# A change to a kernel

A Trainium2 kernel in Tile. Each change is traced through the code before it is run; then its result is given, and at the end why.

## The inputs

From the reference program:

~~~python
D_MODEL = 2048
BATCH = 1
SEQ = 512
DEPTH = 1
HEAD_DIM = 128
N_HEADS = D_MODEL // HEAD_DIM
N_HEADS_A = N_HEADS // 2
N_HEADS_B = N_HEADS - N_HEADS_A
WIDTH_A = N_HEADS_A * HEAD_DIM
WIDTH_B = N_HEADS_B * HEAD_DIM
DIL_CONFIGS = ((128, 1), (512, 4), (2048, 16))
DIL_BLOCK = 128
NSA_KV_GROUPS = 2
NSA_HPG = N_HEADS_B // NSA_KV_GROUPS
KV_WIDTH_B = NSA_KV_GROUPS * HEAD_DIM
CMP_BLOCK = 32
CMP_STRIDE = 16
CMP_HIDDEN = 2 * HEAD_DIM
SEL_BLOCK = 64
SEL_TOP_N = 16
SEL_FORCED_LOCAL = 2
SEL_Q_CHUNK = 64
FORCE_BONUS = 1.0e3
WIN_SIZE = 512
WIN_BLOCK = 128
N_GATES = 3
FFN_HIDDEN = -(-(8 * D_MODEL) // (3 * 256)) * 256
RMS_EPS = 1e-6
NEG_INF = -1e30
COL_SIZES = (WIDTH_A, WIDTH_A, WIDTH_A,
             WIDTH_B,
             KV_WIDTH_B, KV_WIDTH_B,
             KV_WIDTH_B, KV_WIDTH_B,
             KV_WIDTH_B, KV_WIDTH_B,
             N_HEADS_B * N_GATES)
P_IN = sum(COL_SIZES)
kernel_name = "hybrid_dilated_nsa_swiglu_block"
def setup_inputs(seed: int = 0) -> dict:
    key = jax.random.key(seed)
    ks = jax.random.split(key, 20)
    f32 = jnp.float32
    nrm = lambda k, shape, fan_in: jax.random.normal(k, shape, f32) * (fan_in ** -0.5)
    gain = lambda k, shape: 1.0 + 0.02 * jax.random.normal(k, shape, f32)
    return {
        "x": jax.random.normal(ks[0], (BATCH, SEQ, D_MODEL), f32),
        "norm1_g": gain(ks[1], (DEPTH, D_MODEL)),
        "w_in": nrm(ks[2], (DEPTH, D_MODEL, P_IN), D_MODEL),
        "cmp_pe_k": 0.1 * jax.random.normal(ks[3], (DEPTH, CMP_BLOCK, HEAD_DIM), f32),
        "cmp_w1_k": nrm(ks[4], (DEPTH, CMP_BLOCK * HEAD_DIM, CMP_HIDDEN), CMP_BLOCK * HEAD_DIM),
        "cmp_w2_k": nrm(ks[5], (DEPTH, CMP_HIDDEN, HEAD_DIM), CMP_HIDDEN),
        "cmp_pe_v": 0.1 * jax.random.normal(ks[6], (DEPTH, CMP_BLOCK, HEAD_DIM), f32),
        "cmp_w1_v": nrm(ks[7], (DEPTH, CMP_BLOCK * HEAD_DIM, CMP_HIDDEN), CMP_BLOCK * HEAD_DIM),
        "cmp_w2_v": nrm(ks[8], (DEPTH, CMP_HIDDEN, HEAD_DIM), CMP_HIDDEN),
        "grp_norm_a": gain(ks[9], (DEPTH, WIDTH_A)),
        "grp_norm_b": gain(ks[10], (DEPTH, WIDTH_B)),
        "w_out": nrm(ks[11], (DEPTH, WIDTH_A + WIDTH_B, D_MODEL), WIDTH_A + WIDTH_B),
        "norm2_g": gain(ks[12], (DEPTH, D_MODEL)),
        "w_gate": nrm(ks[13], (DEPTH, D_MODEL, FFN_HIDDEN), D_MODEL),
        "w_up": nrm(ks[14], (DEPTH, D_MODEL, FFN_HIDDEN), D_MODEL),
        "w_down": nrm(ks[15], (DEPTH, FFN_HIDDEN, D_MODEL), FFN_HIDDEN),
        "final_g": gain(ks[16], (D_MODEL,)),
    }
def setup_inputs(seed=0):
    import zlib
    import numpy as np
    out = dict(_drawn_inputs(seed))
    spreads = {}
    factors = {'norm1_g': 2.71,
     'cmp_pe_k': 8.0,
     'grp_norm_a': 15.389,
     'grp_norm_b': 15.802,
     'norm2_g': 5.2,
     'final_g': 8.433,
     'cmp_pe_v': 3.109}
    for name, (base, spread) in spreads.items():
        noise = np.random.default_rng([zlib.crc32(name.encode()), seed]).standard_normal(out[name].shape)
        drawn = base * np.exp(spread * noise) if base else spread * noise
        out[name] = __import__('jax').numpy.asarray(drawn.astype(out[name].dtype))
    for name, factor in factors.items():
        out[name] = (out[name] * factor).astype(out[name].dtype)
    return out
~~~

## The kernel

This version passes the check below. Parts that the changes do not touch are left out, as marked.

~~~python
import math
from collections import deque
from contextlib import ExitStack
import numpy as np
import concourse.bass as bass
import concourse.tile as tile
from concourse import mybir
from concourse._compat import with_exitstack
F32 = mybir.dt.float32
F32R = mybir.dt.float32r
AF = mybir.ActivationFunctionType
OP = mybir.AluOpType
# ... lines 13 to 33 left out
K_AT = {"ks": (160, 1888), "kw": (672, 1184)}
K_FRONT = (0, 1728)
W1_AFTER = {"ks": ((0, 0), (0, 0)), "kw": ((0, 0), (0, 2)), "vs": ((1, 3), (1, 3)), "vw": ((1, 3), (1, 1))}
# ... lines 37 to 40 left out
def plan():
    p = [("c", u) for u in range(8)]
    n = 0
    for name in ("ks", "kw", "vs", "vw"):
# ... lines 45 to 49 left out
    for j in range(NH):
        for x, y in (("ks", "kw"), ("vs", "vw")) if j == 4 else ():
            p += pair_units(x, y, 1)
        if not j:
            p += [("in", x, 0, half) for half in range(2) for x in ("qb", "qa")]
        for x, y in (("qb", "qa"), ("ka", "va"))[not j:]:
# ... lines 56 to 63 left out
IN_OFF = {"ks": OFF_KS, "kw": OFF_KW, "vs": OFF_VS, "vw": OFF_VW, "qb": OFF_QB, "qa": OFF_QA,
          "ka": OFF_KA, "va": OFF_VA}
@with_exitstack
def block_kernel(ctx: ExitStack, tc: tile.TileContext, xt, wst, wdn, smalls, wg, w2c, bias, ident_in, out):
    nc = tc.nc
    ctx.enter_context(tc.manual_schedule())
    units = plan()
# ... lines 71 to 88 left out
    slot = {x: base.tile([128, KB * S + 64], F32R, name="a" + x) for x in "hl"}
# ... lines 90 to 101 left out
    def load_to(n):
        while state["dma"] < min(n, len(units)):
# ... lines 104 to 109 left out
            state["dma"] += 1
            if units[u][0] == "pair" and units[u][4] == 0:
                later(3 if pos["half"] else 0, lambda t=t, u=u: pool_e.dma_start(t[:, :MC], wst[u + 3][:, :MC], accum_op=OP.add))
            if units[u] == ("quad", 0, 1):
                pool_e.dma_start(t, wst[u + 1], accum_op=OP.add)
    turns = {}
    def turn(tag, n=2):
        turns[tag] = (turns.get(tag, -1) + 1) % n
        return f"{tag}{turns[tag]}"
    def bank(tag, name):
        return ps.tile([128, 512], F32, tag=turn(tag), name=name)
    def proj_block(name="pp"):
        return bank("proj", name)
    late = {}
    jobs = []
    todo_b = deque()
    lag = deque()
    def wsplit(even):
        return both(wp, 512, MH if even else WH, tag=turn("w", 5), name="w")
    class Job:
        def __init__(self, src, prep=None, post=None, load=None, dst=None, even=False, pieces=False):
            self.src, self.prep, self.post, self.load, self.dst, self.even = src, prep, post, load, dst, even
            self.pieces = pieces
        def first(self):
            if self.load:
                self.load()
            if self.prep:
                self.prep()
            self.h, self.l = self.dst() if self.dst else wsplit(self.even)
            for h, l, src, sign in self.parts():
                act.activation(h, src, AF.Copy, scale=sign)
        def parts(self):
            at = 0
            for src, sign in self.src() if self.pieces else [(self.src(), 1.0)]:
                c = slice(at, at + src.shape[-1])
                at = c.stop
                yield self.h[:, c], self.l[:, c], src, sign
        def second(self):
            for h, l, src, sign in self.parts():
                if sign < 0:
                    dve.scalar_tensor_tensor(l, src, -1.0, h.bitcast(F32), op0=OP.mult, op1=OP.subtract)
                else:
                    dve.tensor_tensor(l, src, h.bitcast(F32), op=OP.subtract)
            if self.post:
                self.post()
    class Twin:
        def __init__(self, subs, even=False):
            self.subs, self.even = subs, even
        def parts(self):
            for s, sub in enumerate(self.subs):
                c = slice(256 * s, 256 * s + 256)
                yield (self.h[:, c], self.l[:, c]) + sub
        def first(self):
            self.h, self.l = wsplit(self.even)
            for h, l, src, prep, post in self.parts():
                if prep:
                    prep()
                act.activation(h, src(), AF.Copy)
        def second(self):
            for h, l, src, prep, post in self.parts():
                dve.tensor_tensor(l, src(), h.bitcast(F32), op=OP.subtract)
                if post:
                    post()
    def half_of(u, k):
        return lambda: raws[u][:, 512 * k:512 * k + 512]
    PAIR = ("P1", "P5", "P2", "P6", "X", "P7", "P3", "Y", "P4")
    unit_of = {}
    AFTER_T = {72, 81, 87, 89, 92, 99, 102, 105, 113, 119, 121, 124, 131, 134, 137, 145, 151, 153, 156, 163, 166,
                 169, 177, 183, 185, 188, 195, 198, 201, 204, 209, 215, 218, 225, 230, 235, 243, 246, 250, 254, 257,
                 259, 262, 268, 275, 278, 282, 286, 289, 291, 294, 300, 307, 310, 314, 318, 321, 323, 326, 332, 339,
                 342}
    def pair_jobs(u):
        COLS = (slice(0, 512), slice(512, MC))
        def part(n, c):
            return lambda: raws[u + n][:, c]
        def add(n, m, c):
            dve.tensor_tensor(raws[u + n][:, c], raws[u + n][:, c], raws[u + m][:, c], op=OP.add)
        def after_p5(c):
            if c.stop == MC:
                for k in COLS:
# ... lines 190 to 196 stand in the diff
        def more(n):
            return lambda: load_to(u + n + 1)
        js = []
        for name in PAIR:
            if name in "XY":
                n = 2 * int(name == "Y")
                js.append(Job(lambda n=n: [(raws[u + n + i][:, MC:], 1.0 - n) for i in range(2)], even=True,
                              pieces=True, post=more(7 if n else 5)))
                continue
            n = {"P1": 1, "P5": 0, "P6": 0, "P2": 2, "P7": 1, "P4": 3, "P3": 2}[name]
            for c in COLS:
                post = {"P5": lambda c=c: after_p5(c), "P2": lambda c=c: after_p2(c)}.get(name)
                if c.stop == MC:
                    post = {"P7": more(6), "P4": more(8)}.get(name, post)
                js.append(Job(part(n, c), post=post, even=len(jobs) + len(js) in AFTER_T))
        return js
    for u, d in enumerate(units):
        if d[0] == "pair":
            if not d[4]:
                jobs += pair_jobs(u)
        elif d[0] not in ("quad", "dn"):
            if d == ("out", 0, 1):
                n_out = len(jobs)
            if d[0] == "w1" and units[u - 1][0] == "in" and W1_AFTER[units[u - 1][1]][units[u - 1][3]][0]:
                unit_of.update({len(jobs) - 1: u - 1, len(jobs): u - 1, len(jobs) + 1: u})
                jobs[-1:-1] = [Job(half_of(u, k), load=lambda u=u: load_to(u + 1), even=True) for k in range(2)]
                continue
            unit_of.update({len(jobs) + k: u for k in range(2)})
            for k in range(2):
                jobs.append(Job(half_of(u, k), load=lambda u=u: load_to(u + 1), even=True))
    k = n_out
    jobs[k + 1], jobs[k + 2] = jobs[k + 2], jobs[k + 1]
    def split_to(n):
        while state["split"] < min(n + 1, len(jobs)):
            i = state["split"]
            jobs[i].first()
            if i:
                jobs[i - 1].second()
            state["split"] += 1
            if state["split"] == state.get("total"):
                jobs[i].second()
    def mm3(o, wh, wl, mh, ml, start, stop):
        pe.matmul(o, wh, mh, start=start, stop=False)
        pe.matmul(o, wh, ml, start=False, stop=False)
        pe.matmul(o, wl, mh, start=False, stop=stop)
    def mm(o, wh, wl, mh, ml, start, stop):
        pe.matmul(o, wh, mh, start=start, stop=False, skip_group_check=True)
        pe.matmul(o, wh, ml, start=False, stop=False, skip_group_check=True)
        pe.matmul(o, wl, mh, start=False, stop=stop, skip_group_check=True)
    pos = {"half": 0}
    sooner = [False]
    side_hook = [lambda: None]
    def next_half():
        i = pos["half"]
        pos["half"] += 1
        split_to(i + (AHEAD[i] if i < len(AHEAD) else 4 if i >= len(jobs) - KB - 1 or sooner[0] else 3))
        if i in unit_of:
            load_to(unit_of[i] + LA)
        while lag and lag[0][0] <= i:
            lag.popleft()[1]()
        j = jobs[i]
        return j.h, j.l
    def later(n, f):
        i = len(lag)
        while i and lag[i - 1][0] > pos["half"] + n:
            i -= 1
        lag.insert(i, (pos["half"] + n, f))
    def flush():
        while lag:
            lag.popleft()[1]()
    def run_unit(subs):
        for k in range(0, len(subs), 4):
            h, l = next_half()
            for s in range(4):
                o, mh, ml, st, sp_ = subs[k + s]
                mm3(o, h[:, 128 * s:128 * s + 128], l[:, 128 * s:128 * s + 128], mh, ml, st, sp_)
                if s % 2:
                    side_hook[0]()
    class Rsqrt:
        def __init__(self, cols, width, eps=None):
# ... lines 277 to 313 left out
    def split_act(i, src, gain, n=0):
# ... lines 315 to 318 left out
        if n:
            later(n, low)
        else:
            low()
    attn = ExitStack()
    ap_ = attn.enter_context(tc.tile_pool(name="attn", bufs=1))
    AREAS = {"T2": (32, 0), "T3": (0, 0), "T4": (0, 32)}
    def area(tag, dtype=F32R):
        front, behind = AREAS[tag]
        n = 2 * M * 256
        return ap_.tile([128, front + n + behind], dtype, tag=tag, name=tag)[:, front:front + n]
# ... lines 330 to 362 left out
    for k in range(KB):
        x = xc.pop(k)
        split_act(k, x, sm[:, SM_G1 + k:SM_G1 + k + 1])
        later(0 if k < KB - 1 else -1, lambda k=k, x=x: square(k, x))
# ... lines 367 to 417 left out
    def mix_load(i):
# ... lines 419 to 422 left out
        if i == 4:
            t = late["pool"].tile([128, 2 * S + 64], F32, tag="qa", name="mxy")
# ... lines 425 to 429 left out
            x, y = (ap_.tile([128, S], F32, tag="slots", name="mx") if p is ap_ else
                    cp.tile([128, S], F32, tag="ku", name="mx", bufs=3) for p in ((ap_, cp) if i % 2 else (cp, cp)))
# ... lines 432 to 437 left out
    def raw_load():
        for n, tag in enumerate(("ka", "va")):
# ... lines 440 to 453 left out
    def mix_parts(i):
# ... lines 455 to 476 left out
        def lows():
# ... lines 478 to 482 left out
        return [scale, sums, highs, lows] if i < 4 else [scale_x, scale_y, diff, sums, highs, lows]
# ... lines 484 to 558 left out
        p2 = ps.tile([128, 512], F32, tag="misc", name="pcmp")
        if s == 0:
            for hb in range(2):
                pe.matmul(p2[:, :64], w2[:, hb, :], h[:, hb, 0, :], start=(hb == 0), stop=(hb == 1))
            dve.tensor_copy(kc, p2[:, :64])
        else:
            for g in range(2):
                for hb in range(2):
                    pe.matmul(p2[:96, 128 * g:128 * g + 128], h[:, hb, g, :, :],
                              w2[:, 2 + hb, :], start=(hb == 0), stop=(hb == 1))
            for g in range(2):
                v = et_h[:, 7 + 3 * g, :]
                act.activation(v[:96], p2[:96, 128 * g:128 * g + 128], AF.Copy)
                dve.tensor_tensor(v[32:64], p2[32:64, 128 * g:128 * g + 128], v[32:64].bitcast(F32), op=OP.subtract)
    comp = [compressed(0), compressed(1)]
    def in_unit(p, half, between=0):
        subs = [(p, ah[:, 8 * half + k, :], al[:, 8 * half + k, :], half == 0 and k == 0,
                 half == 1 and k == 7) for k in range(8)]
        run_unit(subs[:4])
        compression(between)
        run_unit(subs[4:])
    n1 = [0]
    def compression(n):
        for _ in range(n):
            w1_unit(n1[0])
            n1[0] += 1
            if n1[0] in (10, 12):
                next(comp[0], None)
    def kvq(tag):
        return ap_ if tag[1] in "sw" else late["pool"]
    def pair_unit(x, y, at=None, late_fill=False):
        a, b = proj_block(), proj_block()
        if late_fill:
            later(0, lambda: dve.memset(b[:, HI], 0.0))
        else:
            dve.memset(b[:, HI], 0.0)
        place_of = {"P1": (a, LO), "P2": (a, LO), "P3": (a, HI),
                    "P6": (b, LO), "P7": (b, LO), "P4": (b, LO), "P5": (b, HI)}
        operand = {"P1": "B11", "P2": "B21", "P3": "B22", "P4": "T4", "P5": "T1", "P6": "T2", "P7": "T3"}
        s = ap_.tile([128, 2, 256], F32, tag="slots", name="slots")
        def add(o, p, q):
            dve.tensor_tensor(o, p, q, op=OP.add)
        for name in PAIR:
            if name in "XY":
                h, l = next_half()
                now_in[0] = 0
                p = a if name == "X" else b
                for k in range(2):
                    c = slice(128 * k, 128 * k + 128)
                    mm(p, h[:, c], l[:, c], ah[:, 2 * M + k, :], al[:, 2 * M + k, :], False, False)
                    side_hook[0](0.5)
                continue
            p, c = place_of[name]
            th, tl = mixed[operand[name]]
            for part in (range(4), range(4, M)):
                h, l = next_half()
                now_in[0] = 1
                for n, k in enumerate(part):
                    w = slice(128 * n, 128 * n + 128)
                    mm(p[:, c], h[:, w], l[:, w], th[:, k, :], tl[:, k, :], name == "P1" and k == 0,
                       name in ("P3", "P4") and k == M - 1)
                if part.stop < M:
                    side_hook[0](1)
            if name == "P1":
                act.activation(s[:, 0, :], a[:, LO], AF.Copy)
            elif name == "P5":
                act.activation(b[:, LO], s[:, 0, :], AF.Copy)
                act.activation(s[:, 1, :], b[:, HI], AF.Copy)
            elif name == "P6":
                add(s[:, 0, :], s[:, 1, :], b[:, LO])
            elif name == "P7":
                add(b[:, HI], s[:, 1, :], b[:, LO])
            elif name == "P3":
                later(0, lambda: (add(a[:, HI], a[:, HI], s[:, 0, :]), x(a)))
            elif name == "P4":
                now_in[0] = 0
                y(b)
            if at:
                at(name)
            if name != "P4":
# ... lines 639 to 644 stand in the diff
        else:
            f()
    def evac(p, tag, scale=None, keep=False):
        t = tmp(0 if tag in ("qb", "ks") else 1)
        if scale is None:
            dve.tensor_tensor(t, p, r1, op=OP.mult)
        else:
            dve.scalar_tensor_tensor(t, p, scale, r1, op0=OP.mult, op1=OP.mult)
        if tag == "ks":
            kv["all"] = ap_.tile([128, KALL], F32R, tag="kall", name="kall")
        if tag in ("ks", "kw"):
            h, l = (kv["all"][:, at:at + S] for at in K_AT[tag])
        else:
            h, l = both(kvq(tag), S, MH if tag[0] == "k" else WH, tag=tag, name=tag)
        split = [(h, l, t)]
        if tag == "kw":
            split.append(tuple(kv["all"][:, at:at + 128] for at in K_FRONT) + (t[:, :128],))
# ... lines 662 to 668 stand in the diff
        behind(highs)
        return (h, l, t) if keep else (h, l)
    def evac_v(p, n, sign=1.0):
        t = tmp(n)
        dve.scalar_tensor_tensor(t, p, sign, r1, op0=OP.mult, op1=OP.mult)
        return t
    def v_turn(t, tag, v):
        p = ps.tile([128, 512], F32, tag="misc", name="pv")
        for b in range(4):
            pe.transpose(p[:, 128 * b:128 * b + 128], t[:, 128 * b:128 * b + 128], ident)
        h, l = both(kvq(tag), S, WH, tag=tag, name=tag)
        act.activation(h, p, AF.Copy)
        def low():
            dve.tensor_tensor(l, p, h.bitcast(F32), op=OP.subtract)
            v.x = h, l
        cur["after"].append(low)
    SCALE = -1.0 / math.sqrt(HD)
    biases = {}
    def load_bias(i):
        b = late["pool"].tile([128, 512], F32, tag=f"bias{i // 8}", name="bias")
        sp.dma_start(b, bias[i])
        biases[i] = b
    class Att:
        def __init__(self, kind, q, k, v, bias_t, gate, o, first, last, done=None):
            self.kind, self.q, self.k, self.v, self.bias = kind, q, k, v, bias_t
            self.gate, self.o, self.first, self.last, self.done = gate, o, first, last, done
            self.e = {}
            self.over = False
            self.rows = []
            self.begin = now[0] + {"sel": 2, "dil": 3.5}.get(kind, 1.5)
            self.s_steps = ([lambda: self.s([3])] + [lambda t=t: self.joint(t) for t in (2, 1, 0)] if kind == "sel" else
                            [lambda: self.s([3]), lambda: self.s([2]),
                             lambda: self.s([1, 0] if kind == "dil" else [1])])
            self.t_steps = [self.cmp_t, self.cmp_pv] if kind == "cmp" else [
                lambda: self.t([3]), lambda: (self.t([2]), self.t([1, 0])), self.pv]
        def scaled(self, rows, tiles=(), n=0):
            def f():
                if f in self.rows:
                    self.rows.remove(f)
                    rows()
            f.tiles = tiles
            self.rows.append(f)
            later(now_in[0] + n, f)
        def scale_rows(self, e, den, t, guard):
            if guard:
                dve.tensor_scalar(den, den, 1e-30, None, op0=OP.max)
            dve.reciprocal(den, den)
            if self.gate is None:
                dve.tensor_scalar(e, e, den, None, op0=OP.mult)
            else:
                dve.tensor_scalar(e, e, den, gates[:, t, self.gate:self.gate + 1], op0=OP.mult, op1=OP.mult)
        def room(self, t):
            n = (512, 384, 384)[3 - t]
            e = late["pool"].tile([128, n], F32, tag=f"e{t}", name="e")
            o = 0
            for u in (t, 0) if t == 1 else (t,):
                if u not in self.e:
                    self.e[u] = e[:, o:o + 128 * (u + 1)]
                o += 128 * (u + 1)
        def soft(self, todo, then=None):
            for a, p, t, st in todo:
                if a.kind == "cmp":
                    n = 8 * t + 7
                    dve.tensor_tensor_reduce(a.e[:, t, :n], p[:, :n], biases[a.bias][:, 415 - 128 * t:512:16], 1.0, 1e29,
                                             OP.add, OP.min, st[0])
                else:
                    dve.tensor_tensor_reduce(a.e[t], p, biases[a.bias][:, 384 - 128 * t:512], 1.0, 3e38, OP.add, OP.min, st[0])
            def rows(a, t, den):
                return lambda: a.scale_rows(a.e[t], den, t, a.kind == "win")
            def exps():
                for a, p, t, (m, den) in todo:
                    et = a.e[:, t, :8 * t + 7] if a.kind == "cmp" else a.e[t]
                    act.activation(et, et, AF.Exp, bias=m, scale=-1.0, accum_out=den)
                own = {}
                for a, p, t, (m, den) in todo:
                    if a.kind != "cmp":
                        own.setdefault(a, []).append((t, rows(a, t, den)))
                for a, fs in own.items():
                    a.scaled(lambda fs=fs: [f() for _, f in fs], [t for t, _ in fs])
                if then:
# ... lines 749 to 792 left out
        def t(self, tiles):
# ... lines 794 to 803 left out
            lows = []
            for t in tiles:
# ... lines 806 to 809 left out
                lows.append((lo, src, hi))
                o += t + 1
            def low():
                for lo, src, hi in lows:
# ... lines 814 to 817 left out
            behind(low)
# ... lines 819 to 847 left out
        def cmp_t(self):
# ... lines 849 to 855 left out
            behind(lambda: dve.tensor_tensor(et_h[64:96, 0:4, :], src[64:96],
# ... lines 857 to 882 left out
        done = cur["after"]
        cur["after"] = []
        went = now[0] - cur["last"] >= cur["gap"] and advance()
        if went:
            cur["last"] = now[0]
        for f in done:
            f()
        return went
    def waiting():
        return any(a.kind != "cmp" for _, a in cur["ready"])
    def advance():
        went = False
        for _ in range(2):
            turn = cur["turn"]
            cur["turn"] ^= 1
            if turn == 0:
                if cur["t"] is None and cur["ready"] and now[0] - cur["ready"][0][0] >= (4 if cur["ready"][0][1].kind == "cmp" else 3):
                    cur["t"] = cur["ready"].popleft()[1]
                    cur["ti"] = 0
                    cur["tat"] = -9
                a = cur["t"]
                if a is not None:
                    is_pv = cur["ti"] == len(a.t_steps) - 1
                    if cur["ti"] == 1 and not is_pv and now[0] - cur["tat"] < 2:
                        continue
                    if is_pv and (now[0] - cur["tat"] < (2 if a.kind == "cmp" else 2.5) or (a.v is not None and not a.v.ready())):
                        continue
                    a.t_steps[cur["ti"]]()
                    cur["tat"] = now[0]
                    cur["ti"] += 1
                    if cur["ti"] == len(a.t_steps):
                        cur["t"] = None
                    return True
            else:
                if cur["s"] is None and queue and not (isinstance(queue[0], Att) and waiting()):
                    if queue[0].begin > now[0]:
                        continue
                    if isinstance(queue[0], Att):
                        cur["s"] = queue.popleft()
                        cur["si"] = 0
                    else:
                        queue.popleft()()
                        went = True
                        continue
                a = cur["s"]
                if a is not None:
                    t = cur["t"]
                    if t is not None and t.kind != "cmp" and a.kind != "cmp" and cur["ti"] <= min(cur["si"], 1):
                        continue
                    a.s_steps[cur["si"]]()
                    cur["si"] += 1
                    if cur["si"] == len(a.s_steps):
                        cur["s"] = None
                        cur["ready"].append((now[0], a))
                        if a.kind in ("win", "dil") and a.bias % 8 < NH - 1:
                            later(1, lambda: load_bias(a.bias + 1))
                        if a.kind == "sel":
                            cur["ready"].append((now[0], a.cmp))
                    return True
        return went
    def idle():
        return not queue and not cur["after"] and cur["s"] is None and cur["t"] is None and not cur["ready"]
    class V:
        def __init__(self, x=None):
            self.x = x
        def ready(self):
            return self.x is not None
        def __call__(self):
            return self.x
    first_acc = {0: True, 1: True}
    late_acc = {0: -2, 1: -1}
    def head_done(i, grp):
        def f(p):
            if "oh" not in late:
                late["oh"] = base.tile([128, S], F32, tag="r", name="oh", bufs=2)
            osb[i] = o = back(7) if i == 7 else late["oh"]
            act.activation(o, p, AF.Copy)
            if i not in (7, 15):
                pool_e.dma_start(kept_o[i], o)
            t = tmp(2, "osq")
# ... lines 963 to 969 stand in the diff
                first_acc[grp] = False
        return f
    def second_group(i):
        while 8 + i not in osb:
            step()
        split_act(i, osb[8 + i], sm[:, SM_GB + i:SM_GB + i + 1], int(2 < i < 7))
    def last_pair(name):
        if name == "P6":
            while 14 not in osb:
                step()
            place("T2", 8, 9, 10, 11, 12, 13, 14)
            for i, n in enumerate((2, 3, 4, 5, 6, 6, 7)):
                later(n, lambda i=i: second_group(i))
            rest["own"] = lambda: second_group(7)
        elif name == "P7":
            while 6 not in osb:
                step()
            place("T3", -2, -1, 7, 0, 1, 2, 3)
        elif name == "P4":
            place("T4", 4, 5, 6)
    rest = {}
    dils = []
    kv = {}
    def kv_in(name, sign=None):
        def f(p):
            if name[0] == "k":
                kv[name] = evac(p, name, sign)
            else:
                v = kv[name] = V()
                t = evac_v(p, {"vs": 0, "vw": 2 - kv_at[0]}[name], sign or 1.0)
                queue.append(Turn(lambda: v_turn(t, name, v)))
        return f
    kv_at = [0]
    def kv_group(g, w1):
        kv_at[0] = g
        if g:
            for x, y in (("ks", "kw"), ("vs", "vw")):
                pair_unit(kv_in(x), kv_in(y, -1.0))
            return
        for name in ("ks", "kw", "vs", "vw"):
            p = proj_block()
            for half in range(2):
                if name == "kw" and half:
                    mix_load(0)
                    mix_load(1)
                    while tasks or pend:
                        task()
                    hooks[0] = -1
                    sooner[0] = True
                    mixes.extend(lambda x=x: x and mix_step(*x) for x in TURNS)
                in_unit(p, half, W1_AFTER[name][half][0])
                if w1:
                    if name == "ks" and half == 0:
                        gates_out()
                    n = W1_AFTER[name][half][1]
                    while n and (tasks or pend):
                        task()
                    compression(n)
            kv_in(name)(p)
    kv_group(0, True)
    sooner[0] = False
    cmp_.close()
    late["pool"] = attn.enter_context(tc.tile_pool(name="attn2", bufs=1))
    et_h, et_l = (t.rearrange("p (a b) -> p a b", b=128) for t in both(late["pool"], 13 * 128, MH, name="et"))
    late["e3"] = late["pool"].tile([128, 4, 3, 32], F32, name="ecs")
    dve.memset(late["e3"], 0.0)
    dve.memset(et_h[:, 11, :].bitcast(F32), 0.0)
    dve.memset(et_l[:, 11, :].bitcast(F32), 0.0)
    for _ in range(2):
        queue.appendleft(Turn(lambda: next(comp[1], None)))
    side_hook[0] = step
    for j in range(NH):
        if j == 4:
            kv_group(1, False)
        closing[0] = j == NH - 1
        g = j // 4
        bb, ba = 8 + j, j
        took = {}
        def take_qb(p):
            q = evac(p, "qb", SCALE, True)
# ... lines 1050 to 1054 left out
            sel = Att("sel", q, kv["ks"], kv["vs"], bb, 3 * j + 1, o, True, False)
# ... lines 1056 to 1062 left out
        def take_ka(p):
            k = evac(p, "ka")
# ... lines 1065 to 1076 left out
        if j:
            pair_unit(take_qb, lambda p: took.update(q=evac(p, "qa", -SCALE)))
        else:
# ... lines 1080 to 1091 left out
            for n, fs in ((2, (lambda: raw_scale(0), lambda: raw_scale(1))),
# ... lines 1093 to 1100 left out
                          (8, (lambda: took.update(q=evac(first_q["qa"], "qa", SCALE)),)),
                          (9, (part(5, LOWS), lambda: load_bias(bb))), (11, (part(6, SUMS),)), (12, (part(6, HIGHS),)),
                          (13, (part(6, LOWS),)), (14, (lambda: load_bias(ba),))):
                for f in fs:
                    later(n, f)
            first_q = {x: proj_block() for x in ("qb", "qa")}
            for half in range(2):
                for x in ("qb", "qa"):
                    in_unit(first_q[x], half)
                    if half and x == "qb":
# ... lines 1111 to 1124 left out
    def quad_jobs(f, names):
        u = units.index(("quad", f, 0))
# ... lines 1127 to 1183 left out
    def quarter(p, k, name):
        u = units.index(("dn", p, k))
# ... lines 1186 to 1226 left out
    def close_attention():
# ... lines 1228 to 1238 left out
        def close():
# ... lines 1240 to 1254 left out
            for nb, p in pab:
                later(nb // 2, lambda nb=nb, p=p: add_b(nb, p))
        for i in range(8):
            later(i // 2, lambda i=i: split_act(8 + i, osb[i], sm[:, SM_GA + i:SM_GA + i + 1]))
        for n, f in zip(CLOSE, (norms, turn_a, turn_q, close)):
            later(n, f)
# ... lines 1261 to 1290 left out
    for nb in range(2, KB):
# ... lines 1292 to 1298 left out
        if "hs" in rest:
            later(0, lambda nb=nb, p=p: add_b(nb, p))
# ... lines 1301 to 1363 left out
    for i in range(KB):
        nb = PASS2[i]
        p = out_unit(0)
        later(0, lambda nb=nb, p=p: dve.tensor_tensor(hs[:, nb, :], hs[:, nb, :], p, op=OP.add))
        for i, f in enumerate(terms(nb)):
            later(i + 1, f)
    for n in range(8):
        later(4 + n, lambda n=n: high("B22", n, hs[:, 8 + n, HI], gain2(8 + n)))
        later(5 + n, lambda n=n: low("B22", n, hs[:, 8 + n, HI], gain2(8 + n)))
# ... lines 1373 to 1479 left out
    def finish(f, g, u, c):
# ... lines 1481 to 1486 left out
        if wait:
            later(wait - 1, silu)
# ... lines 1489 to 1498 left out
        later(n, up)
        if f > FB - PH:
            later(n + 1, lambda: dve.scalar_tensor_tensor(l, u, -1.0, h.bitcast(F32), op0=OP.mult, op1=OP.subtract))
    held = {}
    def keep_40():
        u, h, l = held.pop(FB - PH), ah[:, 12, :], al[:, 12, :]
        act.activation(h, u, AF.Copy)
        later(1, lambda: dve.tensor_tensor(l, u, h.bitcast(F32), op=OP.subtract))
# ... lines 1507 to 1548 left out
    def add_residual(nb):
# ... lines 1550 to 1555 left out
        later(4, scale)
# ... lines 1557 to 1573 left out
    for kind, a, b in sched:
        if kind == "s":
# ... lines 1576 to 1580 left out
            if a == NPH - 2 and len(b) == 1 and b[0][1] == "P4":
                later(1, keep_40)
# ... lines 1583 to 1585 left out
        if (f, name) in AWAY:
            first, n, at = AWAY[f, name]
            for i in range(n):
                later(at + 8 * i // 5, lambda nb=first + i: put_away(nb))
        if f in RESIDUAL and name in ("P6", "P7"):
            add_residual(RESIDUAL[f] + (name == "P7"))
        if name == "P5" and f in (FB - 3, FB - 2):
            for n in range(8):
                later(n, lambda nb=8 * (f - FB + 3) + n: bring_back(nb))
        if 0 < f <= FB - PH and name == order(f)[2]:
            for i, s in enumerate(hidden_terms(f)):
                later(i, s)
# ... lines 1598 to 1603 left out
        if f == 0:
            if name == "P7":
# ... lines 1606 to 1608 left out
                later(1, lambda r=r: st.update(inv=Spread(r.z), r2=Spread(r.y)))
            if name == "P6":
# ... lines 1611 to 1615 left out
                later(5, lambda: act.activation(inv, pinv, AF.Copy))
                st["u"] = early()
            if name in ("P1", "P6", "P3"):
                later(0 if name == "P1" else 1, lambda name=name: after(0, name))
        elif name in ("P1", "P6", "P7", "P2", "P3"):
            later({(FB - 1, "P2"): 0, (FB - 1, "P3"): 3}.get((f, name), 1), lambda f=f, name=name: after(f, name))
# ... lines 1622 to 1699 left out
def _layout(a):
    x = np.asarray(a["x"])[0]
    xt = np.ascontiguousarray(x.T).reshape(16, 128, 512)
    units = plan()
# ... lines 1704 to 1706 left out
    wst = np.empty((len(units), 128, 1024), np.float32)
# ... lines 1708 to 1710 left out
    for i, u in enumerate(units):
# ... lines 1712 to 1765 left out
~~~

## The check

Each version is built for the chip and then run in the instruction-level simulator with its race detector on. The run must end, and the outputs must be finite and agree with the reference within bounds. A version can fail by a data race, a semaphore race, a deadlock, NaN or inf, wrong values, a read of memory that it has not written, or a refusal by the build. The simulator fills memory that was never written with NaN and refuses most reads of bytes that still belong to an earlier tile. Tile gives a tile its slot at its first write; tiles of one tag take their slots in the order in which the code first writes them, while other ready work may be reordered; a deadlock over slots is found when the kernel is built.

## Change 1, to the kernel above

~~~diff
--- before.py
+++ after.py
@@ -190,7 +190,7 @@
                     add(0, 1, k)
                 pool_e.dma_start(raws[u + 1][:, :MC], wst[u][:, :MC], accum_op=OP.add)
         def after_p2(c):
-            if units[u][1] in ("ks", "vs"):
+            if units[u][1] in ("ks", "vs") or units[u][1:4] == ("qb", "qa", 4):
                 add(2, 0, c)
             else:
                 pool_e.dma_start(raws[u + 2][:, c], raws[u][:, c], accum_op=OP.add)
@@ -639,6 +639,7 @@
                 side_hook[0](0.25 * (M - 4))
     now_in = [0]
     closing = [False]
+    LOWS_AFTER = {"ka": 1, "qa": 4}
     def behind(f, at_once=False):
         if side_hook[0] is step and not closing[0] and not at_once:
             cur["after"].append(f)
@@ -662,7 +663,10 @@
         def highs():
             for h, l, src in split:
                 act.activation(h, src, AF.Copy)
-            behind(lows, tag == "qb")
+            if tag in LOWS_AFTER:
+                later(LOWS_AFTER[tag], lows)
+            else:
+                behind(lows, tag == "qb")
         def lows():
             for h, l, src in split:
                 dve.tensor_tensor(l, src, h.bitcast(F32), op=OP.subtract)
@@ -963,7 +967,7 @@
             act.activation(t, p, AF.Square)
             a = places.get(late_acc[grp])
             if a is not None:
-                later(0, lambda: dve.tensor_tensor(a, a, t, op=OP.add))
+                later(int(i == 15), lambda: dve.tensor_tensor(a, a, t, op=OP.add))
             else:
                 how = {} if first_acc[grp] else {"accum_op": OP.add}
                 pool_e.dma_start(kept_acc[:, grp, :], t, **how)
~~~

### Trace

1. The hunks in order.
   - `after_p2`: for the pair unit with `units[u][1:4] == ("qb", "qa", 4)`, the update of `raws[u + 2][:, c]` moves from `pool_e.dma_start(..., accum_op=OP.add)` to `add(2, 0, c)` on the vector engine.
   - `LOWS_AFTER = {"ka": 1, "qa": 4}` is a new dictionary beside `now_in` and `closing`.
   - `highs()` in `evac`: for tags `ka` and `qa`, `lows` goes to `later(n, lows)` instead of `behind(lows, ...)`.
   - `head_done`: the add of `t` (from `tmp(2, "osq")`) into `a` moves from `later(0, ...)` to `later(1, ...)` when `i == 15`.

2. Does the tuple match, and are the operands legal? Units are `("pair", x, y, j, n)`, since `d[4]` and `units[u][4] == 0` are read; `pair_units(x, y, 1)` supplies the index for the group. So `[1:4]` is `(x, y, j)`, and the test picks pair 4 of qb/qa if the unseen builder uses j. If it never matches, the hunk does nothing. If it matches, `add(2, 0, c)` computes `raws[u+2][:, c] += raws[u][:, c]`, the same sum as the DMA, on two SBUF tiles of equal start partition. The branch already runs this for ks and vs.

3. Is `raws[u]` in the state that P2 expects? PAIR order is P1 (raw 1), P5 (raw 0), P2 (raw 2). P2's post runs in `second()` after that job's subtract has read `raws[u+2]`. Later P4 uses raw 3, P3 uses raw 2. `after_p5` stands partly in the diff: for `c.stop == MC` it runs an `add(0, 1, k)` loop, and the DMA into `raws[u + 1]` follows. Both engine paths read `raws[u]` at the same program point, so the value is equal. Tile derives read-after-write and write-after-write waits from the accesses, so P3's first read waits on the add. The X and Y jobs read columns from `MC` on, disjoint from `c`. A slot reload of `raws[u]` by `load_to` after `more(...)` is ordered after the add as an accessor of the tile.

4. Is `LOWS_AFTER` defined before `highs` runs? It is assigned beside `now_in`, before any `kv_group` or `pair_unit` call; `evac` runs later. Name resolution holds.

5. Do `ka`/`qa` lows come before the first read of `l`? Formerly `behind(lows)` appended to `cur["after"]`, and `step` swaps that list and runs it at the end of one step: roughly one side-hook. Now `qa` lows wait four halves counted from when `highs` runs. `highs` itself went through `behind(highs)`, so it runs at a step. Att of kind "dil" has `begin = now[0] + 3.5`, `now[0]` being at construction. What unit is `now`? Side hooks are called with weights such as `0.25 * (M - 4)`; the lines defining `step` are left out.

6. When is the "dil" Att built? In `take_ka`, lines 1065 to 1076, left out; it takes `took["q"]`. In a `pair_unit(take_qb, qa)`, y runs at P4, the last name, and x by `later(0)` after P3. `ka`/`va` form the next pair unit: 16 halves of P jobs (seven names of two) plus X and Y. `take_ka` runs after its P3, near half 15 of that unit. So `qa`'s lows, at about one step plus four halves into the ka/va unit, land well ahead of the first score matmul.

7. For `j == 0`, `qa` is evacuated by `later(8, took.update(q=evac(first_q["qa"], ...)))`, `ka` in the following pair unit; 8 + 1 + 4 = 13 halves, again before `take_ka` near the end of a 16-half unit, plus 3.5 of begin.

8. `ka`: highs at the next step after `take_ka`, then lows one half later. With begin 3.5 after construction, S step 3 cannot start before `now` + 3.5. If highs lands at about 0.5 and lows at the next `next_half` whose index reaches `pos + 1`, `lag[0][0] <= i`, with pos already incremented: `later(1)` fires two halves onward, about 2.5. `now_in` values of 0 or 1 and `later(now_in[0] + n)` indicate a hook per half of about unit weight. That precedes 3.5.

9. In closing, `behind` runs its function at once when `closing[0]`; now lows instead waits one or four halves. For `ka` at `j == 7`, highs is immediate, lows two halves on, still under 3.5.

10. `t` lifetime: `tmp(0 or 1)` holds `src` until `lows`. `qa` and `ka` both use `tmp(1)`; `kw` too, and `vw` with `tmp(2 - kv_at[0])` in group 1. Could another `tmp(1)` be first written before `qa`'s lows read `t`? At j == 3 the following pair after ka/va is group 1; after `qa` at P4 comes ka/va, whose `take_ka` writes tmp(1) some 15 halves later, past four. After `ka` at P3 (`later(0)`), `y` for va runs at P4, two to four halves on: `evac_v(p, n)` with an n for va not printed. PAIR ends P3, Y, P4: Y one half, P4 two. P4's `y(b)` runs inside the third half after P3, the lows having fired by then.

11. `head_done` for `i == 15`: `t` is `tmp(2)`, read one half later. Its accumulator place, in `T3`, is read by `norms` via `close_attention`. Head 15 is B's last; `second_group(7)` in `rest["own"]` and the group statistic follow. `places.get(-1)` is placed with T3 at P7. The lambda captures `a`, `t` locally. The consumer's lines are left out, and `flush` exists; sequential `later` order keeps equal deadlines in insertion order, but a consumer already emitted within one half would see an incomplete sum.

12. Forecast: three hunks close on the order of `later` deadlines and Tile's tracked accesses. The riskiest new access is `ka`'s low half read by the first dil score, closed by `"dil": 3.5` in `begin`; the head 15 sum rests on unseen lines. Passing is likelier than wrong values.

Verdict before the run: it passes the check (chance of passing: 77 in 100).

### Result

The version passed the check.

## Why change 1 passed

A near version deadlocked:

~~~text
DeadlockException: Deadlock detected!
Tile bias_1937 (needed by I-1938, InstDMACopy from kernel.py::693) is waiting for a slot of tag 'bias1' of pool 'attn2' (bufs=1); all of that tag's slots are held by bias_1524.
Tile tmp_1843 (needed by I-1844, InstTensorScalarPtr from kernel.py::677) is waiting for a slot of tag 'tmp1' of pool 'attn' (bufs=1); all of that tag's slots are held by tmp_1784.
If the tiles on a line above must be live at the same time, raise bufs= for their tag or give some of them another tag.
  line 1764, in kernel: with tile.TileContext(nc) as tc:
~~~

From that version to this one:

~~~diff
--- before.py
+++ after.py
@@ -640,5 +640,5 @@
     now_in = [0]
     closing = [False]
-    LOWS_AFTER = {"ka": 2, "qa": 4}
+    LOWS_AFTER = {"ka": 1, "qa": 4}
     def behind(f, at_once=False):
         if side_hook[0] is step and not closing[0] and not at_once:
~~~

The fragile place is the slot of tag `tmp1`, one slot by the message. `evac(p, "ka")` fills `tmp(1)`, and its last reader is `lows`. The same pair's second result then fills a temporary in `evac_v`.

P3 queues `x(a)` with `later(0, ...)`, so `take_ka` runs in Y's `next_half()`. Call Y's index i. `highs` runs there at once when closing, otherwise at a hook inside Y, with `pos["half"]` already i+1. `later(1, lows)` is therefore due at i+2, P4's second half, and runs in that half's `next_half()`. `y(b)` comes after that half's matmuls. The reader of the old temporary thus precedes the new write on the vector engine, whose queue the Trainium skill gives as strict FIFO.

With `"ka": 2`, `lows` is due at i+3, the next unit's first half, behind `y(b)`. The write waits for a slot that only a later instruction of its own queue frees. The message shows this: `tmp_1843`, written by InstTensorScalarPtr, waits on `tmp_1784`, likely the `ka` temporary. Counting lines from the diff headers puts the write at `evac_v`'s `scalar_tensor_tensor`. The `bias1` wait is likely a consequence: readers of `bias_1524` stuck behind the blocked write. The rule comes from the message and Tile's slot rule: under `tc.manual_schedule()`, which keeps each engine's instructions in the order written, a tile's last reader must be issued before the next write of its one slot when both sit in one engine's queue.

On a chip. No chip run of this version is shown, and a pass in the simulator leaves that open.

The trace in hindsight. The forecast was right. Step 10 decided it: it asked for the next `tmp(1)` write and placed `lows` before `y(b)`, which is the margin the near version lost. It treated this as a lifetime question without naming the slot deadlock, and step 12 then ranked the dil score's read as riskiest, though the near run broke at `tmp1`.

Step 6's "near half 15" is one half late: P1, P5, P2, P6, X, P7 and P3 take 13 halves, so `take_ka` runs in half 14. Its "16 halves of P jobs" is the whole unit: the P jobs take 14, X and Y one each. Step 10's "some 15 halves later" is likewise 14. Both conclusions survive.

Steps 6, 7, 8 and 11 lean on left-out lines; step 8's unit of `now` is a guess. The pass settles that the unprinted temporary index for va and the head 15 sum do no harm in the simulator.

To carry over. When a change delays the last reader of a single-slot temporary by half-units under `tc.manual_schedule()`, count the exact half in which it is issued and compare it with the next write of that tag on the same engine. Here one more half put the reader behind the write.
